# A change to a kernel

A Trainium2 kernel in Tile. Each change is traced through the code before it is run; then its result is given, and at the end why.

## The inputs

From the reference program:

~~~python
D_MODEL = 1024
BATCH = 1
SEQ = 256
DEPTH = 2
HEAD_DIM = 64
ROPE_THETA = 500000.0
ROT_DIM = HEAD_DIM // 4
BLOCK = 128
EPS = 1e-6
NEG = -1e30
DILATED_PATTERNS = ((128, 1), (512, 4), (2048, 16))
A_HEADS_PER_GROUP = 4
A_HEADS = A_HEADS_PER_GROUP * len(DILATED_PATTERNS)
A_WIDTH = A_HEADS * HEAD_DIM
A_OUT = A_HEADS_PER_GROUP * HEAD_DIM
B_HEADS = 4
B_QK_WIDTH = B_HEADS * 2 * HEAD_DIM
B_V_DIM = 2 * HEAD_DIM
B_V_WIDTH = B_HEADS * B_V_DIM
POOL_WINDOWS = (2, 4, 8, 16)
C_GROUPS = len(POOL_WINDOWS)
C_GROUP_DIM = 128
C_WIDTH = C_GROUPS * C_GROUP_DIM
N_BRANCH = 3
OFF_QA = 0
OFF_KA = OFF_QA + A_WIDTH
OFF_VA = OFF_KA + A_WIDTH
OFF_QB = OFF_VA + A_WIDTH
OFF_KB = OFF_QB + B_QK_WIDTH
OFF_VB = OFF_KB + B_QK_WIDTH
OFF_C = OFF_VB + B_V_WIDTH
OFF_G = OFF_C + C_WIDTH
IN_COLS = OFF_G + N_BRANCH * D_MODEL
D_FF = 3584
N_EXPERTS = 8
TOP_K = 2
N_DENSE = (DEPTH + 1) // 2
N_MOE = DEPTH // 2
kernel_name = "hybrid_dilated_diff_pool_moe_block"
~~~

The reference program's inputs, by name, type and shape:

~~~text
x: float32 [1, 256, 1024]
positions: int32 [1, 256]
norm1_g: float32 [2, 1024]
w_in: float32 [2, 1024, 7424]
b_gate: float32 [2, 3, 1024]
diff_lambda: float32 [2, 4, 64]
diff_subln_g: float32 [2, 128]
pool_w: float32 [2, 4, 128, 128]
pool_scale: float32 [2, 512]
w_proj_a: float32 [2, 256, 1024]
w_proj_b: float32 [2, 512, 1024]
w_proj_c: float32 [2, 512, 1024]
w_out: float32 [2, 1024, 1024]
norm2_g: float32 [2, 1024]
ffn_w_gate: float32 [1, 1024, 3584]
ffn_w_up: float32 [1, 1024, 3584]
ffn_w_down: float32 [1, 3584, 1024]
moe_router: float32 [1, 1024, 8]
moe_w_gate: float32 [1, 8, 1024, 3584]
moe_w_up: float32 [1, 8, 1024, 3584]
moe_w_down: float32 [1, 8, 3584, 1024]
final_norm_g: float32 [1024]
~~~

## The kernel

This version passes the check below. Parts that the changes do not touch are left out, as marked.

~~~python
import math
from contextlib import ExitStack
import numpy as np
import concourse.bass as bass
import concourse.tile as tile
from concourse import mybir
from concourse._compat import with_exitstack
F32 = mybir.dt.float32
F32R = mybir.dt.float32r
BF16 = mybir.dt.bfloat16
I32 = mybir.dt.int32
AF = mybir.ActivationFunctionType
OP = mybir.AluOpType
AX = mybir.AxisListType
T, DM, DEPTH, HD = 256, 1024, 2, 64
NT, KD = T // 128, DM // 128
EPS, NEG = 1e-6, -1e30
AH = 12
OFF_QA, OFF_KA, OFF_VA, OFF_QB, OFF_KB, OFF_VB, OFF_C, OFF_G = 0, 768, 1536, 2304, 2816, 3328, 3840, 4352
DFF, NE = 3584, 8
NBF = DFF // 512
POOL_WINDOWS = (2, 4, 8, 16)
DIL = ((128, 1), (512, 4), (2048, 16))
SCALE = HD ** -0.5
PI = math.pi
def _constants():
    parts, off = [], {}
    def put(name, a):
        off[name] = (sum(p.shape[1] for p in parts), a.shape[1])
        parts.append(np.ascontiguousarray(a, dtype=np.float32))
# ... lines 31 to 46 left out
    put("iota", np.tile(np.arange(1, 257), (128, 1)))
    put("tri", i[:, None] < i[None, :])
    put("low", np.tile((np.arange(NE)[None, :] < np.arange(NE)[:, None]).reshape(1, -1), (128, 1)))
    put("inv", np.tile(500000.0 ** (-np.arange(0, 16, 2) / 16.0), (128, 1)))
    return np.concatenate(parts, axis=1), off
def _two_pi_parts(n, bits):
    parts, rest = [], 2 * PI
    for _ in range(n):
        e = math.floor(math.log2(rest)) - bits + 1
        c = math.floor(rest / 2.0 ** e) * 2.0 ** e
        parts.append(c)
        rest -= c
    return parts + [rest]
class Cols:
    def __init__(self, pieces, per):
        self.pieces, self.per = pieces, per
    def at(self, k, i, n=128):
        return [a[:, k % self.per, i * n:(i + 1) * n] for a in self.pieces[k // self.per]]
    def dest(self, k, n, i):
        return [a[:, k % self.per:k % self.per + n, i * 128:(i + 1) * 128] for a in self.pieces[k // self.per]]
@with_exitstack
def trunk(ctx: ExitStack, tc: tile.TileContext, coff, cst, x, positions, norm1_g, w_in, b_gate, diff_lambda,
          diff_subln_g, pool_w, pool_scale, w_proj_a, w_proj_b, w_proj_c, w_out, norm2_g,
          ffn_w_gate, ffn_w_up, ffn_w_down, moe_router, moe_w_gate, moe_w_up, moe_w_down,
          final_norm_g, out, dbg=None):
    nc = tc.nc
    dbg = dbg or {}
    V, S, G, PE = nc.vector, nc.scalar, nc.gpsimd, nc.tensor
    WARM = (14, 10, 5, 8)
    RA, RB, WA, WB, LROPE, LC, TAB = 3, 3, 1, 2, 2, 2, 2
    CAPS = {"tmp": 4, "P": 6, "PT": 3, "A": 2, "B": 2}
    NRAW, NRAW2, NRAW3, NHALF = 3, 5, 5, 6
    cp = ctx.enter_context(tc.tile_pool(name="const", bufs=1))
    wp = ctx.enter_context(tc.tile_pool(name="weights", bufs=1))
    sp = ctx.enter_context(tc.tile_pool(name="state", bufs=1))
    pp = ctx.enter_context(tc.tile_pool(name="psum", bufs=4, space=bass.MemoryType.PSUM))
    ctx.enter_context(tc.manual_schedule())
    def acc():
        return pp.tile([128, 512], F32, tag="acc", name="acc")
    def tmp():
        return pp.tile([128, 512], F32, tag="tmp", name="tmp")
    plan, halves = [], []
    def use(src, fn):
        plan.append(("w", [len(raws)], fn))
        raws.append((src, src.shape[0] // 128, src.shape[1]))
        n = src.shape[0] * src.shape[1] // (128 * 1024)
        halves.extend((len(raws) - 1, h) for h in range(n))
        first.append(len(halves) - n)
    def use_group(srcs, fn):
        ids = []
        for s in srcs:
            use(s, None)
            ids += plan.pop()[1]
        plan.append(("g", ids, fn))
    def do(fn, *a):
        plan.append(("f", fn, a))
    raws, first = [], []
    raw_t, conv_t = {}, {}
    st = {"dma": 0, "conv": 0, "hi": 0, "rate": 2, "half": 0}
    rings = []
    def pump(limit=1 << 30):
        while st["dma"] < min(len(raws), limit):
            u = st["dma"]
            ring = next((q for q in rings if q[3] < q[2]), None)
            if ring is None:
                return
            ring[3] += 1
            src, nk, ncol = raws[u]
            r = ring[0].tile([128, 2048], F32, tag=ring[1], name=ring[1], bufs=ring[2])
            rk, sk = r[:, :nk * ncol].rearrange("p (k c) -> p k c", k=nk), src.rearrange("(k p) c -> p k c", p=128)
            for a, b in ((0, 2), (2, 4)) if limit == 1 else ((0, nk),):
                nc.sync.dma_start(rk[:, a:b], sk[:, a:b])
            raw_t[u] = (r, ring)
            st["dma"] += 1
    def convert_hi(upto):
        while st["hi"] < min(upto, len(halves)):
            u, h = halves[st["hi"]]
            hi = wp.tile([128, 1024], F32R, tag="wh", name="wh", bufs=NHALF)
            S.activation(hi, raw_t[u][0][:, h * 1024:(h + 1) * 1024], AF.Copy)
            conv_t[st["hi"]] = hi
            st["hi"] += 1
    def convert(upto):
        while st["conv"] < min(upto, len(halves)):
            j = st["conv"]
            u, h = halves[j]
            c = raws[u][2]
            convert_hi(j + 1)
            hi = conv_t[j]
            lo = wp.tile([128, 1024], F32R, tag="wl", name="wl", bufs=NHALF)
            V.tensor_tensor(lo, raw_t[u][0][:, h * 1024:(h + 1) * 1024], hi.bitcast(F32), op=OP.subtract)
            conv_t[j] = [t.rearrange("p (k c) -> p k c", c=c) for t in (hi, lo)]
            st["conv"] += 1
            if j + 1 == len(halves) or halves[j + 1][0] != u:
                raw_t.pop(u)[1][3] -= 1
                pump()
    bg = []
    def ready(lag=1, when=None, **holds):
        return lag, when, holds
    def add_bg(name, gen, prio=5):
        it = [name, gen, prio, 0, None, {}, {}]
        bg.append(it)
        bg.sort(key=lambda t: t[2])
        advance(it)
    def advance(it):
        it[5] = it[6]
        try:
            lag, when, holds = next(it[1]) or ready()
            it[3], it[4], it[6] = st["half"] + lag, when, holds
        except StopIteration:
            bg.remove(it)
    def allowed(it, rush=False):
        if it[4] is not None and not it[4]() or not rush and it[3] > st["half"]:
            return False
        return all(n + sum(o[5].get(k, 0) for o in bg if o is not it) <= CAPS[k] for k, n in it[6].items())
    def step_bg():
        st["half"] += 1
        n = st["rate"]
        for it in list(bg):
            if n and allowed(it):
                advance(it)
                n -= 1
    def pending(pre):
        return any(it[0].startswith(pre) for it in bg)
    def finish_bg(name=""):
        while pending(name):
            it = next((it for it in bg if it[0].startswith(name) and allowed(it, True)), None)
            if it is None:
                it = next(it for it in bg if allowed(it, True))
            advance(it)
            st["half"] += 1
    def run_plan():
        for op in plan:
            if op[0] == "f":
                op[1](*op[2])
                continue
            js = [j for u in op[1] for j in range(first[u], first[u + 1] if u + 1 < len(first) else len(halves))]
            if op[0] == "w":
                for h, j in enumerate(js):
                    convert(j + NHALF)
                    op[2](h, *conv_t.pop(j))
                    step_bg()
            else:
                def get(n):
                    convert(js[n] + 1)
                    return conv_t[js[n]]
                op[2](get, js[0])
                for j in js:
                    conv_t.pop(j)
                step_bg()
        for q in (plan, halves, raws, first):
            q.clear()
        st.update(dma=0, conv=0, hi=0)
    def mm3(ps, xh, xl, wh, wl, start, stop):
        PE.matmul(ps, xh, wl, start=start, stop=False)
        PE.matmul(ps, xh, wh, start=False, stop=False)
        PE.matmul(ps, xl, wh, start=False, stop=stop)
    def split(hi, lo, src, scale=None):
        if scale is None:
            S.activation(hi, src, AF.Copy)
            V.tensor_tensor(lo, src, hi.bitcast(F32), op=OP.subtract)
        else:
            S.activation(hi, src, AF.Copy, scale=scale)
            V.scalar_tensor_tensor(lo, src, scale, hi.bitcast(F32), op0=OP.mult, op1=OP.subtract)
    def const(name, lo=0, hi=None):
        o, n = coff[name]
        return cst[:, o + lo:o + (n if hi is None else hi)]
    def load_const(name, eng=None):
        t = cp.tile([128, coff[name][1]], F32, tag=name, name=name)
        nc.sync.dma_start(t, const(name))
        return t
    xt = [sp.tile([128, DM], F32, tag=f"x{i}", name=f"x{i}") for i in range(NT)]
    def bcast(src, n, tag, bufs=1, eng=None, pool=None):
        t = (pool or sp).tile([128, n], F32, tag=tag, name=tag, bufs=bufs)
        nc.sync.dma_start(t, bass.AP(tensor=src.tensor, offset=src.offset, ap=[[0, 128], [1, n]]))
        return t
    def gain(src, eng=None):
        return bcast(src, DM, "gain", eng=eng)
    junk = cp.tile([128, 256], BF16, tag="junk", name="junk")
    V.memset(junk, 0.0)
    def warm(n):
        p = tmp()
        for _ in range(2 * n):
            PE.matmul(p[:, :256], junk[:, :128], junk, start=True, stop=True)
    def small(n, name, dt=F32, bufs=2):
        return sp.tile([128, n], dt, tag=name, name=name, bufs=bufs)
    def rsqrt(ssq, n, mean, mul=1.0, step=lambda: None):
        v = small(n, f"rv{n}")
        V.tensor_scalar(v, ssq[:, 0:n], -0.5 / mean, -0.5 * EPS, op0=OP.mult, op1=OP.add)
# ... lines 235 to 249 left out
    def gained(i, n):
        if n == 0:
            st["y", i] = sp.tile([128, DM], F32, tag="nat", name="nat", bufs=2)
        c = slice(n * 512, (n + 1) * 512)
        V.tensor_tensor(st["y", i][:, c], xt[i][:, c], st["gb"][:, c], op=OP.mult)
    def add(i, n, ps):
        c = slice(n * 512, (n + 1) * 512)
        V.tensor_tensor(xt[i][:, c], xt[i][:, c], ps[n][i], op=OP.add)
    def squares(i, n):
        if (i, n) == (0, 0):
            st["ssq"] = small(2 * NT, "ssq")
            st["sq"] = tmp()
        S.activation(st["sq"], xt[i][:, n * 512:(n + 1) * 512], AF.Square,
                     accum_out=st["ssq"][:, n * 2 + i:n * 2 + i + 1])
    def inv_rms(step=lambda: None):
        q = st["ssq"]
        V.tensor_tensor(q[:, 0:2], q[:, 0:2], q[:, 2:4], op=OP.add)
        step()
        st["r"] = rsqrt(q, NT, DM, step=step)
    def of(r, i):
        return r[:, i:i + 1]
    def transposed(y, i, dst, k0, scale=None, bank=tmp):
        p = bank()
        for k in range(4):
            PE.transpose(p[:, k * 128:(k + 1) * 128], y[:, k * 128:(k + 1) * 128], ident)
        n = min(4, dst.per)
        for k in range(0, 4, n):
            hi, lo = dst.dest(k0 + k, n, i)
            split(hi, lo, p[:, k * 128:(k + n) * 128].rearrange("p (k t) -> p k t", k=n), scale)
    def new_hT():
        return Cols([[sp.tile([128, KD, T], F32R, tag=t, name=t) for t in ("hTh", "hTl")]], KD)
    def pieces(pool, tag, bufs, n):
        return Cols([[pool.tile([128, 2, T], F32R, tag=tag, name="cols", bufs=bufs) for _ in range(2)]
                     for _ in range(n // 2)], 2)
    def begin_T(i, bank=tmp, halves=(0, 1)):
        if i == 0:
            st["hT"] = st["new"]()
        for h in halves:
            transposed(st["y", i][:, h * 512:(h + 1) * 512], i, st["hT"], h * 4, bank=bank)
    def last_group(ps, mm, route=False):
        def fn(get, j):
            hs = [get(n) for n in range(4)]
            convert(j + 5)
            for n in range(2):
                mm(0, n, hs)
            for n in range(2):
                add(0, n, ps)
                gained(0, n)
            convert(j + 6)
            mm(1, 0, hs)
            add(1, 0, ps)
            gained(1, 0)
            begin_T(0)
            if route:
                for n in range(2):
                    squares(0, n)
                squares(1, 0)
                convert_hi(j + 7)
            else:
                convert(j + 7)
            mm(1, 1, hs)
            add(1, 1, ps)
            gained(1, 1)
            if route:
                squares(1, 1)
                begin_T(1, halves=(0,))
            else:
                convert(j + 8)
        return fn
    def table(func):
        t = small(1, "table")
        S.activation(t, ident[:, 0:1], func)
    def first_group(ps, bank, start=False, func=None):
        def mm(i, hs, k, last=False):
            group_mm(ps[i], st["hT"], hs, k * 2, i, k == 0, last)
        def fn(get, j):
            if start:
                hs = [get(n) for n in range(2)]
                mm(0, hs, 0)
                for n in range(2):
                    gained(1, n)
                begin_T(1, bank)
                mm(1, hs, 0)
                hs = [get(n) for n in range(2, 4)]
                mm(0, hs, 2, True)
                convert(j + 5)
                for i in range(NT):
                    for n in range(2):
                        squares(i, n)
                mm(1, hs, 2, True)
            else:
                hs = [get(n) for n in range(3)]
                mm(0, hs, 0)
                hs += [get(3)]
                begin_T(1, bank)
                mm(0, hs[3:], 3, True)
                convert(j + 6)
                for i in range(NT):
                    for n in range(2):
                        squares(i, n)
                mm(1, hs, 0, True)
            if func is not None:
                table(func)
            inv_rms()
            convert(j + 9)
        return fn
    def group_mm(ps, hT, hs, k0, i, start, stop):
        k = k0
        nk = sum(h[0].shape[1] for h in hs)
        for hi, lo in hs:
            for kk in range(hi.shape[1]):
                xh, xl = hT.at(k, i)
                mm3(ps, xh, xl, hi[:, kk], lo[:, kk], start and k == k0, stop and k == k0 + nk - 1)
                k += 1
    trig = {}
    def rope_tables():
# ... lines 366 to 368 left out
        a = cp.tile([128, NT, 8], F32, tag="ang", name="ang")
        for i in range(NT):
            V.tensor_scalar(a[:, i], inv, pos[:, i:i + 1], None, op0=OP.mult)
        n = cp.tile([128, NT, 8], F32, tag="angn", name="angn")
        ni = cp.tile([128, NT, 8], I32, tag="angi", name="angi")
# ... lines 374 to 383 left out
        for nm, sc in (("sin", 1.0), ("half", 0.5)):
            trig[nm] = cp.tile([128, NT, 8], F32, tag=nm, name=nm)
            S.activation(trig[nm], a, AF.Sin, scale=sc)
        yield
        c = cp.tile([128, NT, 8], F32, tag="cos", name="cos")
# ... lines 389 to 391 left out
    def rope(z):
        for i in range(NT):
            zz = z[:, i].rearrange("p (h d) -> p h d", d=HD)
            x1, x2 = zz[:, :, 0:8], zz[:, :, 8:16]
            c = trig["cos"][:, i:i + 1].to_broadcast([128, 8, 8])
            s = trig["sin"][:, i:i + 1].to_broadcast([128, 8, 8])
            t = [mpa.tile([128, 8, 8], F32, tag=f"rt{j}", name=f"rt{j}") for j in range(4)]
            V.tensor_tensor(t[0], x1, c, op=OP.mult)
# ... lines 400 to 404 left out
    def mixer(l):
        L = {}
        lam_init = 0.8 - 0.6 * math.exp(-0.3 * l)
        def mt(shape, tag, bufs=1, dt=F32):
            return (mp if tag in ("qk", "gate") else mpa).tile(shape, dt, tag=tag, name=tag, bufs=bufs)
        def loads():
            if l == 0:
                for g in range(4):
                    nc.sync.dma_start(masks[g], const(f"mask{g}"))
            st["gb"] = gain(norm2_g[l])
            L["pw"] = mt([128, 4, 128], "pw")
            nc.sync.dma_start(L["pw"], pool_w[l].rearrange("g c e -> c g e"))
            L["ps"] = mt([128, 4], "ps")
            for g in range(4):
                nc.sync.dma_start(L["ps"][:, g:g + 1], pool_scale[l, g * 128:(g + 1) * 128].rearrange("(p o) -> p o", o=1))
            L["sg"] = mt([128, 1], "sg")
            nc.sync.dma_start(L["sg"], diff_subln_g[l].rearrange("(p o) -> p o", o=1))
            L["dl"] = bcast(diff_lambda[l].rearrange("a d -> (a d)"), 256, "dl", pool=mpa)
        def lam():
# ... lines 424 to 436 left out
        def z_block(c, n, evac):
            state = {}
            def half(h, hi, lo):
                if h == 0:
                    state["ps"] = [acc(), acc()]
                hT = L["hT"]
                nk = hi.shape[1]
                k0 = state.get("k", 0)
                state["k"] = k0 + nk
                for i in range(NT):
                    group_mm(state["ps"][i][:, :n], hT, [(hi, lo)], k0, i, k0 == 0, k0 + nk == KD)
            def fn(h, hi, lo):
                if "n" not in state:
                    half(0, hi, lo)
                else:
                    half(1, hi, lo)
                state["n"] = 1
                if state["k"] == KD:
                    evac([p[:, :n] for p in state["ps"]])
            if c == 0:
                ps = [None, None]
                def start():
                    ps[:] = [acc(), acc()]
                do(start)
                use_group([w_in[l, kk * 512:(kk + 1) * 512, c:c + n] for kk in range(2)], first_group(ps, tmp, l == 0))
                do(lambda: L.update(hT=st["hT"], r=st["r"]))
                do(lambda: evac(ps))
                return
            for kk in ((0, 1) if n == 512 else (None,)):
                use(w_in[l, kk * 512:(kk + 1) * 512, c:c + n] if kk is not None else w_in[l, :, c:c + n], fn)
        def to_sbuf(dst, ps):
            for i, (d, p) in enumerate(zip(dst, ps)):
                S.activation(d, p, AF.Copy, scale=of(L["r"], i))
        def ev_qk(key, nb):
            def f(ps):
                if L.get("rope", 0) >= 2:
                    finish_bg(f"rope{L['rope'] - 2}")
                z = mt([128, NT, 512], "zq", 2)
                to_sbuf([z[:, 0], z[:, 1]], ps)
                add_bg(f"rope{L.get('rope', 0)}", rope_T(key, nb, z), 1)
                L["rope"] = L.get("rope", 0) + 1
            return f
        def rope_T(key, nb, z):
            yield ready(0, lambda: not pending("tables"))
            rope(z)
            yield ready(LROPE, tmp=1)
# ... lines 483 to 494 left out
        def ev_nat(key, w, c0=0):
            def f(ps):
                if key not in L:
                    if key == "zc":
                        finish_bg("rope3")
                    L[key] = mt([128, NT, w], "zq", 2) if key == "zc" else mt([128, NT, w], key)
                n = ps[0].shape[1]
                to_sbuf([L[key][:, i, c0:c0 + n] for i in range(NT)], ps)
            return f
        def scores(qt, kt, par):
            r = slice(par * 64, par * 64 + 64)
            p = tmp()
            PE.matmul(p[:, 0:128], qt[r, 0:128], kt[r, 0:128], start=True, stop=True)
            PE.matmul(p[:, 128:384], qt[r, 128:256], kt[r, 0:256], start=True, stop=True)
            return p
        def mask_max(p, mask, m0, m1):
            P = mt([128, 384], "P", 6)
            for a, b, m in ((0, 128, m0), (128, 384, m1)):
                V.tensor_tensor_reduce(P[:, a:b], p[:, a:b], mask[:, a:b], 1.0, -3.0e38,
                                       op0=OP.add, op1=OP.max, accum_out=m)
            return P
        def exps(P, nm, ls):
            for (a, b), n_, s_ in zip(((0, 128), (128, 384)), nm, ls):
                S.activation(P[:, a:b], P[:, a:b], AF.Exp, bias=n_, scale=SCALE, accum_out=s_)
        def transpose3(P):
            p = tmp()
            for j in range(3):
                PE.transpose(p[:, j * 128:(j + 1) * 128], P[:, j * 128:(j + 1) * 128], ident)
            return p
        def evac3(p):
            t = mt([128, 384], "PT", 3)
            S.activation(t, p[:, :384], AF.Copy)
            return t
        def attn_a(h):
            yield ready(0, lambda: len(L.get("qa", [])) == 6, tmp=3, A=1)
            pr, par = divmod(h, 2)
            if h == 0:
# ... lines 532 to 539 left out
            P = [mask_max(ps[g], masks[g], m[:, g:g + 1], m[:, 3 + g:4 + g]) for g in range(3)]
            m3 = m.rearrange("p (i g) -> p i g", g=3)
            M = small(2, "aM")
# ... lines 543 to 545 left out
            d = small(6, "ad")
            V.tensor_tensor(d.rearrange("p (i g) -> p i g", g=3), m3, M[:, :, None].to_broadcast([128, 2, 3]), op=OP.subtract)
            yield ready(1, P=3, A=1)
            ls = small(6, "al")
# ... lines 550 to 563 left out
            V.tensor_tensor(c.rearrange("p (i g) -> p i g", g=3), e.rearrange("p (i g) -> p i g", g=3),
                            den[:, :, None].to_broadcast([128, 2, 3]), op=OP.mult)
            yield ready(1, tmp=1, A=1)
            o = tmp()
# ... lines 568 to 583 left out
        def attn_a_tail():
            yield ready(1, lambda: not any(pending(f"A{h}") for h in range(4)), tmp=1)
            L["outA"] = pieces(mp, "qk", 10, 2)
            p = tmp()
            for k in range(2):
                for i in range(NT):
                    PE.transpose(p[:, k * 256 + i * 128:k * 256 + (i + 1) * 128],
                                 L["oa"][:, i, k * 128:(k + 1) * 128], ident)
            yield ready()
            split(*L["outA"].pieces[0], p.rearrange("p (k t) -> p k t", k=2))
        def pool_c():
# ... lines 595 to 599 left out
            for g2 in range(2):
                p = tmp()
                for j in range(2):
# ... lines 603 to 606 left out
                    PE.matmul(p[:, j * 256 + 128:j * 256 + 256], cc[0], b[:, 128:256], start=True, stop=False)
                    PE.matmul(p[:, j * 256 + 128:j * 256 + 256], cc[1], b[:, 256:384], start=False, stop=True)
                yield ready()
                d = mt([128, 512], "gate", 12)
# ... lines 611 to 613 left out
                for j in range(2):
                    g = g2 * 2 + j
                    PE.matmul(p[:, j * 256:(j + 1) * 256], L["pw"][:, g], d[:, j * 256:(j + 1) * 256], start=True, stop=True)
                yield ready(1, lambda: L["nA"] == 4)
                hi, lo = pieces(mp, "qk", 10, 2).pieces[0]
                L["outC"].pieces.append([hi, lo])
                for j in range(2):
                    g = g2 * 2 + j
                    split(hi[:, j], lo[:, j], p[:, j * 256:(j + 1) * 256], L["ps"][:, g:g + 1])
                if g2 == 0:
                    yield ready(tmp=1)
        def attn_b(h):
            yield ready(0, lambda: not pending("rope"), tmp=2, B=1)
            if "ob" not in L:
                L["ob"] = mt([128, NT, 512], "zq", 2)
# ... lines 629 to 633 left out
            P = [mask_max(ps[c], masks[3], m[:, 2 * c:2 * c + 1], m[:, 2 * c + 1:2 * c + 2]) for c in range(2)]
# ... lines 635 to 656 left out
            v = L["vb"][:, :, h * 128:(h + 1) * 128]
            PE.matmul(o[:, 0:128], pt[:, 0:128], v[:, 0], start=True, stop=True)
            PE.matmul(o[:, 128:256], pt[:, 128:256], v[:, 0], start=True, stop=False)
            PE.matmul(o[:, 128:256], pt[:, 256:384], v[:, 1], start=False, stop=True)
            yield ready()
            S.activation(L["ob"][:, :, h * 128:(h + 1) * 128], o[:, :256].rearrange("p (i d) -> p i d", i=2), AF.Copy)
        def attn_b_tail():
            yield ready(1, lambda: not any(pending(f"B{h}") for h in range(4)))
            ssq = small(8, "bssq")
            scr = mt([128, 128], "bscr")
# ... lines 667 to 673 left out
            for i in range(NT):
                o = L["ob"][:, i].rearrange("p (h d) -> p h d", h=4)
                V.tensor_tensor(o, o, r[:, i * 4:i * 4 + 4][:, :, None].to_broadcast([128, 4, 128]), op=OP.mult)
            yield ready(1, tmp=1)
            L["outB"] = pieces(mp, "qk", 10, 4)
            for b in range(2):
# ... lines 680 to 684 left out
                yield ready()
                split(*L["outB"].pieces[b], p.rearrange("p (j t) -> p j t", j=2), L["sg"])
                if b == 0:
                    yield ready(tmp=1)
        def bias_load(n, g):
            L["bias", n, g] = bcast(b_gate[l, g, n * 512:(n + 1) * 512], 512, "bias", 2, pool=mp)
        def ev_gate(n, g):
            def f(ps):
                for i in range(NT):
                    t = mt([128, 512], "gate", 12)
                    V.scalar_tensor_tensor(t, ps[i], of(L["r"], i), L["bias", n, g], op0=OP.mult, op1=OP.add)
                    S.activation(t, t, AF.Tanh, scale=0.5)
                    L["gate", n, g, i] = t
            return f
        def proj(n, g, w, key, alloc, mid=None):
            state = {"k": 0}
            nk = w.shape[1] // 128
            def fn(h, hi, lo):
                if h == 0:
                    state["ps"] = [alloc(), alloc()]
                for i in range(NT):
                    for kk in range(hi.shape[1]):
                        k = state["k"] + kk
                        xh, xl = L[key].at(k, i)
                        mm3(state["ps"][i], xh, xl, hi[:, kk], lo[:, kk], k == 0, k == nk - 1)
                state["k"] += hi.shape[1]
                if state["k"] < nk:
                    if mid is not None:
                        mid[0](*mid[1:])
                    return
                for i in range(NT):
                    t = L["gate", n, g, i]
                    if g == 2:
                        if n == 0:
                            L["mix", i] = sp.tile([128, DM], F32, tag="nat", name="nat", bufs=2)
                        V.scalar_tensor_tensor(L["mix", i][:, n * 512:(n + 1) * 512], t, 1.0, state["ps"][i],
                                               op0=OP.add, op1=OP.mult)
                    else:
                        V.scalar_tensor_tensor(t, t, 1.0, state["ps"][i], op0=OP.add, op1=OP.mult)
                        mx = L["mix", i][:, n * 512:(n + 1) * 512]
                        V.tensor_tensor(mx, mx, t, op=OP.add)
            use(w[l, :, n * 512:(n + 1) * 512], fn)
        def mixT(n):
            if n == 0:
                L["mT"] = new_hT()
            for i in range(NT):
                transposed(L["mix", i][:, n * 512:(n + 1) * 512], i, L["mT"], n * 4, 0.5)
        for b in range(3):
            z_block(b * 512, 512, ev_qk("qa", b))
            if b == 0:
                do(loads)
                do(lambda: add_bg("lam", lam(), 1))
                if l == DEPTH - 1:
                    do(router_loads)
# ... lines 739 to 742 left out
        def start_a():
            for h in range(4):
                add_bg(f"A{h}", attn_a(h), 3)
            add_bg("Atail", attn_a_tail(), 3)
            st["rate"] = RA
        def start_b():
            for h in range(4):
                add_bg(f"B{h}", attn_b(h), 4)
            add_bg("Btail", attn_b_tail(), 4)
            st["rate"] = RB
# ... lines 753 to 756 left out
        z_block(OFF_C, 512, ev_nat("zc", 512))
        do(lambda: add_bg("C", pool_c(), 2))
        do(start_b)
        order = [(n, g) for n in range(2) for g in (2, 0, 1)]
# ... lines 761 to 779 left out
        W = {}
        def out_fn(kk, n):
            def fn(h, hi, lo):
                if kk == 0 and h == 0:
                    W[n] = [acc(), acc()]
                for i in range(NT):
                    group_mm(W[n][i], L["mT"], [(hi, lo)], kk * 4 + h * 2, i, kk == 0 and h == 0, False)
            return fn
        use(ws[0:512, 0:512], out_fn(0, 0))
        do(mixT, 1)
        use(ws[0:512, 512:1024], out_fn(0, 1))
        Wp = [None, None]
        do(lambda: Wp.__setitem__(slice(0, 2), [W[0], W[1]]))
        if l == 0:
            do(lambda: st.update(new=lambda: pieces(mp, "qk", 10, KD)))
        def mm(i, n, hs):
            group_mm(Wp[n][i], L["mT"], hs[2 * n:2 * n + 2], 4, i, False, True)
        use_group([ws[512:1024, n * 512:(n + 1) * 512] for n in range(2)], last_group(Wp, mm, l == DEPTH - 1))
    def ffn(wg, wu, wd):
        F = {}
        def gate_up(key, w, b, mid=None):
            state = {"k": 0}
            def fn(h, hi, lo):
                if state["k"] == 0:
                    F[key] = [tmp(), tmp()]
                k0 = state["k"]
                for i in range(NT):
                    group_mm(F[key][i], st["hT"], [(hi, lo)], k0, i, k0 == 0, k0 + 2 == KD)
                state["k"] += 2
            for kk in range(2):
                use(w[kk * 512:(kk + 1) * 512, b * 512:(b + 1) * 512], fn)
                if kk == 0 and mid is not None:
                    do(*mid)
        def act(b):
            F["a"] = []
            for i in range(NT):
                s = mp.tile([128, 512], F32, tag="gate", name="gate", bufs=12)
                S.activation(s, F["g"][i], AF.Silu, scale=of(st["r"], i))
                a = mp.tile([128, 512], F32, tag="gate", name="gate", bufs=12)
                V.scalar_tensor_tensor(a, F["u"][i], of(st["r"], i), s, op0=OP.mult, op1=OP.mult)
                F["a"].append(a)
        def aT(b):
            F["aT", b] = pieces(mp, "gate", 12, 4)
            for i in range(NT):
                transposed(F["a"][i], i, F["aT", b], 0)
        def down(b, mid=None):
            for n in range(2):
                if n and mid is not None:
                    do(*mid)
                def fn(h, hi, lo, n=n):
                    if b == 0 and h == 0:
                        F["y", n] = [acc(), acc()]
                    for i in range(NT):
                        group_mm(F["y", n][i], F["aT", b], [(hi, lo)], h * 2, i, b == 0 and h == 0, False)
                use(wd[b * 512:(b + 1) * 512, n * 512:(n + 1) * 512], fn)
        gs = [None, None]
        def start():
            F["g"] = [tmp(), tmp()]
            gs[:] = F["g"]
        do(start)
        use_group([wg[kk * 512:(kk + 1) * 512, 0:512] for kk in range(2)], first_group(gs, acc, func=AF.Silu))
        for b in range(NBF):
            if b == 1:
                do(lambda: st.update(gb=gain(norm1_g[1])))
            if b:
                gate_up("g", wg, b, (aT, b - 1))
            gate_up("u", wu, b)
            do(act, b)
            if b:
                down(b - 1, (aT, b) if b == NBF - 1 else None)
        b = NBF - 1
        Y = [None, None]
        do(lambda: Y.__setitem__(slice(0, 2), [F["y", 0], F["y", 1]]))
        do(lambda: st.update(new=new_hT))
        def mm(i, n, hs):
            group_mm(Y[n][i], F["aT", b], hs[2 * n:2 * n + 2], 0, i, False, True)
        use_group([wd[b * 512:(b + 1) * 512, n * 512:(n + 1) * 512] for n in range(2)], last_group(Y, mm))
    def router_loads():
        R["wr"] = small(KD * NE, "wr", bufs=1)
        nc.sync.dma_start(R["wr"].rearrange("p (k e) -> p k e", e=NE), moe_router[0].rearrange("(k p) e -> p k e", p=128))
        for n in ("tri", "low", "iota"):
            R[n] = load_const(n)
    def router_consts():
        R["r"] = cp.tile([128, KD, 2, NE], F32R, tag="rr", name="rr")
        split(R["r"][:, :, 0], R["r"][:, :, 1], R["wr"].rearrange("p (k e) -> p k e", e=NE))
        tri = cp.tile([128, 128], BF16, tag="trib", name="trib")
        V.tensor_copy(tri, R["tri"])
        R["tri"] = tri
        R["one"] = cp.tile([128, 128], BF16, tag="oneb", name="oneb")
        V.memset(R["one"], 1.0)
    def open_ring():
        mpa_cm.__exit__(None, None, None)
        E["cm1"] = tc.tile_pool(name="ring", bufs=1, side="right")
        rings.append([E["cm1"].__enter__(), "raw2", NRAW2, 0])
        pump()
    def open_moe():
        mp_cm.__exit__(None, None, None)
        E["cm"] = tc.tile_pool(name="moe", bufs=1)
        E["p"] = E["cm"].__enter__()
        hT = Cols([[E["p"].tile([128, KD, T], F32R, tag="raw3", name="h2T", bufs=NRAW3) for _ in range(2)]], KD)
        st["new"] = lambda: hT
        E["ring"] = [E["p"], "raw3", NRAW3, 2]
        rings.append(E["ring"])
        pump()
    def route():
        low, trib, oneb = R["low"], R["tri"], R["one"]
        selb = ep.tile([128, NT, NE], BF16, tag="selb", name="selb")
        gate = ep.tile([128, NT, NE], F32, tag="gates", name="gates")
        posm = ep.tile([128, NT, NE], F32, tag="posm", name="posm")
        sel, lg, rank = (ep.tile([128, NT, NE], F32, tag=n, name=n) for n in ("sel", "lg", "rank"))
        lgp = tmp()
        def logits(i):
            for k in range(KD):
                for j, x in enumerate(st["hT"].at(k, i)):
                    PE.matmul(lgp[:, i * 16:i * 16 + 16], x, R["r"][:, k].rearrange("p a e -> p (a e)"),
                              start=k == 0 and j == 0, stop=k == KD - 1 and j == 1)
        def top2():
            p = lgp[:, :NT * 16].rearrange("p (i a e) -> p i a e", i=NT, a=2)
            V.tensor_copy(lg, p[:, :, 0])
            yield
            V.tensor_tensor(lg, lg, p[:, :, 1], op=OP.add)
            yield
            rows = lg[:, :, None, :].to_broadcast([128, NT, NE, NE])
            cols = lg[:, :, :, None].to_broadcast([128, NT, NE, NE])
            gt = ep.tile([128, NT, NE, NE], F32, tag="gt", name="gt")
            ge = ep.tile([128, NT, NE, NE], F32, tag="ge", name="ge")
            V.tensor_tensor(ge, rows, cols, op=OP.is_equal)
            V.tensor_tensor(gt, rows, cols, op=OP.is_gt)
            for i in range(NT):
                V.tensor_tensor(ge[:, i], ge[:, i], low.rearrange("p (a b) -> p a b", a=NE), op=OP.mult)
            yield
            V.tensor_tensor(gt, gt, ge, op=OP.add)
            yield
            V.tensor_reduce(rank, gt, axis=AX.X, op=OP.add)
            yield
            V.tensor_scalar(selb, rank, 1.5, None, op0=OP.is_lt)
            yield
            V.tensor_copy(sel, selb)
        logits(0)
        begin_T(1, halves=(1,))
        logits(1)
        warm(WARM[1])
        convert(st["hi"])
        E["ring"][3] -= 2
        chain = top2()
        inv_rms(lambda: next(chain, None))
        for _ in chain:
            pass
        pos_p = tmp()
        cnt_p = tmp()
        PE.matmul(pos_p[:, 0:NE], trib, selb[:, 0], start=True, stop=True)
        PE.matmul(pos_p[:, NE:2 * NE], oneb, selb[:, 0], start=True, stop=False)
        PE.matmul(pos_p[:, NE:2 * NE], trib, selb[:, 1], start=False, stop=True)
        PE.matmul(cnt_p[:, 0:NE], oneb, selb[:, 0], start=True, stop=False)
        PE.matmul(cnt_p[:, 0:NE], oneb, selb[:, 1], start=False, stop=True)
        warm(WARM[2])
        V.scalar_tensor_tensor(posm.rearrange("p i e -> p (i e)"), pos_p[:, :NT * NE], 1.0,
                               sel.rearrange("p i e -> p (i e)"), op0=OP.add, op1=OP.mult)
        R["h"] = [st["y", i] for i in range(NT)]
        R["gate"], R["posm"], R["lg"], R["sel"], R["r"] = gate, posm, lg, sel, st["r"]
        R["cntp"] = cnt_p
    def scale_h():
        for i in range(NT):
            for n in range(2):
                y = R["h"][i][:, n * 512:(n + 1) * 512]
                S.activation(y, y, AF.Copy, scale=of(R["r"], i))
                yield
        st["gb"] = gain(final_norm_g)
    def count():
        mx = small(1, "cmax", bufs=1)
        V.tensor_reduce(mx, R["cntp"][:, 0:NE], axis=AX.X, op=OP.max)
        R["cnt"] = small(1, "cnti", I32, bufs=1)
        V.tensor_copy(R["cnt"], mx)
    def gates():
        lg, sel, gate, r = R["lg"], R["sel"], R["gate"], R["r"]
        m = small(NT, "gm")
        V.tensor_reduce(m, lg, axis=AX.X, op=OP.max)
        V.scalar_tensor_tensor(m, m, -1.0, r[:, 0:NT], op0=OP.mult, op1=OP.mult)
        yield
        ex = small(NT * NE, "gex").rearrange("p (i e) -> p i e", i=NT)
        for i in range(NT):
            S.activation(ex[:, i], lg[:, i], AF.Exp, bias=of(m, i), scale=of(r, i))
        table(AF.Silu)
        yield
        V.tensor_tensor(ex, ex, sel, op=OP.mult)
        d = small(NT, "gd")
        V.tensor_reduce(d, ex, axis=AX.X, op=OP.add)
        V.reciprocal(d, d)
        V.tensor_tensor(gate, ex, d[:, :, None].to_broadcast([128, NT, NE]), op=OP.mult)
    def moe(base, wg, wu, wd):
        def one_hot(e, r=None):
            X = R.setdefault(e, {}) if r is None and base == 0 and e == 0 else R.update({e: {}}) or R[e]
            X["P"] = [ep.tile([128, 128], F32, tag=f"P{i}", name=f"P{i}") for i in range(NT)]
            for i in range(NT):
                args = (None, OP.is_equal) if r is None else (of(r, i), OP.is_equal, OP.mult)
                V.tensor_scalar(X["P"][i], R["iota"][:, base:base + 128], R["posm"][:, i, e:e + 1], *args)
        def gather(e):
            X = R[e]
            xg = sp.tile([128, 2, KD, 128], F32R, tag="hTh", name="xg")
            X["xg"] = Cols([[xg[:, 0], xg[:, 1]]], KD)
            for q in range(2):
                p = tmp()
                for k in range(4):
                    kk = q * 4 + k
                    for i in range(NT):
                        PE.matmul(p[:, k * 128:(k + 1) * 128], R["h"][i][:, kk * 128:(kk + 1) * 128], X["P"][i],
                                  start=i == 0, stop=i == NT - 1)
                split(xg[:, 0, q * 4:q * 4 + 4], xg[:, 1, q * 4:q * 4 + 4], p.rearrange("p (k s) -> p k s", k=4))
        def slots2(e):
            yield ready(1, lambda: not pending("gates"), tmp=2)
            X = R[e]
            p = tmp()
# ... lines 992 to 997 left out
            X["PT"] = ep.tile([128, T], F32R, tag="PT", name="PT")
# ... lines 999 to 1001 left out
        def gate_up(e, key, w, b, mid=None):
            state = {"k": 0}
            def fn(h, hi, lo):
                X = R[e]
                if state["k"] == 0:
                    X[key] = tmp()
                k0 = state["k"]
                group_mm(X[key], X["xg"], [(hi, lo)], k0, 0, k0 == 0, k0 + 2 == KD)
                state["k"] += 2
            for kk in range(2):
# ... lines 1012 to 1014 left out
        def act(e, b):
            X = R[e]
            s = ep.tile([128, 512], F32, tag="s", name="s", bufs=1)
            S.activation(s, X["g"], AF.Silu)
            V.tensor_tensor(s, s, X["u"], op=OP.mult)
            X["a"] = s
        def aT(e, b):
            X = R[e]
            X["aT", b] = Cols([[ep.tile([128, 4, 128], F32R, tag=f"aT{j}", name=f"aT{j}", bufs=2) for j in range(2)]], 4)
            transposed(X["a"], 0, X["aT", b], 0)
        def down(e, b, mid=None):
            for n in range(2):
                if n and mid is not None:
                    do(*mid)
                def fn(h, hi, lo, n=n):
                    X = R[e]
                    if b == 0 and h == 0:
                        X["y", n] = acc()
                    group_mm(X["y", n], X["aT", b], [(hi, lo)], h * 2, 0, b == 0 and h == 0, b == NBF - 1 and h == 1)
                use(wd[e, b * 512:(b + 1) * 512, n * 512:(n + 1) * 512], fn)
        def scale(e, n):
            X = R[e]
            if n == 0:
                ys = sp.tile([128, 2, 2, 512], F32R, tag="hTl", name="ys")
                X["ys"] = [ys[:, 0], ys[:, 1]]
            split(X["ys"][0][:, n], X["ys"][1][:, n], X["y", n], X["sg"])
        def scatter(e, n, i):
            X = R[e]
            p = tmp()
            for j in range(2):
                PE.matmul(p, X["PT"][:, i * 128:(i + 1) * 128], X["ys"][j][:, n], start=j == 0, stop=j == 1)
            V.tensor_tensor(xt[i][:, n * 512:(n + 1) * 512], xt[i][:, n * 512:(n + 1) * 512], p, op=OP.add)
        def combine(e):
            for n in range(2):
                scale(e, n)
                yield
            for n in range(2):
                for i in range(NT):
                    yield
                    scatter(e, n, i)
        def last_half(e, n):
            for i in range(NT):
                scatter(e, n, i)
        here = len(halves)
        do(lambda: one_hot(0, R["r"] if base == 0 else None))
        do(gather, 0)
        if base == 0:
            do(one_hot, 0)
            do(lambda: convert(here + NHALF))
            do(lambda: add_bg("gates", gates()))
            do(lambda: add_bg("h2", scale_h(), 4))
            do(count)
        seq = [(e, b) for e in range(NE) for b in range(NBF)]
        for j, (e, b) in enumerate(seq):
            gate_up(e, "g", wg[e], b, (aT, *seq[j - 1]) if j else None)
            gate_up(e, "u", wu[e], b)
            do(act, e, b)
            if b == 4:
                do(lambda e=e: add_bg("slots", slots2(e)))
            more = e + 1 < NE
            if b == NBF - 2 and more:
                do(one_hot, e + 1)
            if j:
                down(*seq[j - 1], (gather, e + 1) if b == NBF - 1 and more else None)
                if b == 0:
                    do(lambda e=e: add_bg(f"S{e}", combine(e - 1)))
                if b == 3:
                    do(finish_bg)
        do(aT, *seq[-1])
        e = NE - 1
        down(*seq[-1], (scale, e, 0))
        do(last_half, e, 0)
        do(scale, e, 1)
        do(last_half, e, 1)
    mp_cm = tc.tile_pool(name="mix", bufs=1)
    mp = mp_cm.__enter__()
    mpa_cm = tc.tile_pool(name="attn", bufs=1, side="right")
    mpa = mpa_cm.__enter__()
    masks = []
    for g in range(4):
        masks.append(mpa.tile([128, 384], F32, tag=f"mask{g}", name=f"mask{g}"))
    R, E = {}, {}
    class Late:
        def __getattr__(self, n):
            return getattr(E["p"], n)
    ep = Late()
    def begin():
        warm(WARM[0])
        for n in range(2):
            gained(0, n)
        st.update(new=new_hT)
        begin_T(0)
        warm(WARM[3])
        add_bg("tables", rope_tables(), 0)
    do(begin)
    mixer(0)
    ffn(ffn_w_gate[0], ffn_w_up[0], ffn_w_down[0])
    mixer(1)
    do(route)
    moe(0, moe_w_gate[0], moe_w_up[0], moe_w_down[0])
    rings.append([wp, "raw", NRAW, 0])
    nc.sync.dma_start(xt[0], x[0, 0:128])
    ident = load_const("ident", nc.sync)
    st["gb"] = gain(norm1_g[0], nc.sync)
    pump(1)
    nc.sync.dma_start(xt[1], x[0, 128:256])
    inv = load_const("inv")
    posi = cp.tile([128, NT], I32, tag="posi", name="posi")
    for i in range(NT):
        nc.sync.dma_start(posi[:, i:i + 1], positions[0, i * 128:(i + 1) * 128].rearrange("(p o) -> p o", o=1))
    pump()
    run_plan()
    most = nc.values_load(R["cnt"][0:1, 0:1], min_val=0, max_val=T)
    with tc.If(most > 128):
        moe(128, moe_w_gate[0], moe_w_up[0], moe_w_down[0])
        pump()
        run_plan()
    ssq = small(2 * NT, "fssq", bufs=1)
    ys = [sp.tile([128, DM], F32, tag="nat", name="nat", bufs=2) for _ in range(NT)]
    for n in range(2):
        c = slice(n * 512, (n + 1) * 512)
        S.activation(ys[0][:, c], xt[0][:, c], AF.Square, accum_out=ssq[:, n * 2:n * 2 + 1])
        V.tensor_tensor_reduce(ys[1][:, c], xt[1][:, c], xt[1][:, c], 1.0, 0.0, op0=OP.mult, op1=OP.add,
                               accum_out=ssq[:, n * 2 + 1:n * 2 + 2])
    V.tensor_tensor(ssq[:, 0:2], ssq[:, 0:2], ssq[:, 2:4], op=OP.add)
    r = rsqrt(ssq, NT, DM)
    for i in range(NT):
        for n in range(2):
            c = slice(n * 512, (n + 1) * 512)
            V.scalar_tensor_tensor(ys[i][:, c], xt[i][:, c], r[:, i:i + 1], st["gb"][:, c], op0=OP.mult, op1=OP.mult)
            nc.sync.dma_start(out[0, i * 128:(i + 1) * 128, c], ys[i][:, c])
    E["cm1"].__exit__(None, None, None)
    E["cm"].__exit__(None, None, None)
_INS = ["x", "positions", "norm1_g", "w_in", "b_gate", "diff_lambda", "diff_subln_g", "pool_w", "pool_scale",
        "w_proj_a", "w_proj_b", "w_proj_c", "w_out", "norm2_g", "ffn_w_gate", "ffn_w_up", "ffn_w_down",
        "moe_router", "moe_w_gate", "moe_w_up", "moe_w_down", "final_norm_g"]
def kernel(**inputs):
    import concourse.bacc as bacc
    from concourse.bass_utils import run_bass_kernel_spmd
    nc = bacc.Bacc("TRN2", target_bir_lowering=False, num_devices=1)
    arrays, args = {}, []
    cst, coff = _constants()
    for name in _INS:
        a = np.ascontiguousarray(inputs[name])
        arrays[f"in_{name}"] = a
        args.append(nc.dram_tensor(f"in_{name}", a.shape, mybir.dt.from_np(a.dtype), kind="ExternalInput").ap())
    arrays["in_const"] = cst
    c = nc.dram_tensor("in_const", cst.shape, mybir.dt.from_np(cst.dtype), kind="ExternalInput").ap()
    args.append(nc.dram_tensor("out_x", (1, T, DM), F32, kind="ExternalOutput").ap())
# ... lines 1164 to 1168 left out
~~~

## The check

Each version is built for the chip and then run in the instruction-level simulator with its race detector on. The run must end, and the outputs must be finite and agree with the reference within bounds. A version can fail by a data race, a semaphore race, a deadlock, NaN or inf, wrong values, a read of memory that it has not written, or a refusal by the build. The simulator fills memory that was never written with NaN and refuses most reads of bytes that still belong to an earlier tile. Tile gives a tile its slot at its first write; tiles of one tag take their slots in the order in which the code first writes them, while other ready work may be reordered; a deadlock over slots is found when the kernel is built.

## Change 1, to the kernel above

~~~diff
--- before.py
+++ after.py
@@ -281,11 +281,11 @@
     def pieces(pool, tag, bufs, n):
         return Cols([[pool.tile([128, 2, T], F32R, tag=tag, name="cols", bufs=bufs) for _ in range(2)]
                      for _ in range(n // 2)], 2)
-    def begin_T(i, bank=tmp, halves=(0, 1)):
+    def begin_T(i, bank=tmp, halves=(0, 1), raw=False):
         if i == 0:
             st["hT"] = st["new"]()
         for h in halves:
-            transposed(st["y", i][:, h * 512:(h + 1) * 512], i, st["hT"], h * 4, bank=bank)
+            transposed((xt[i] if raw else st["y", i])[:, h * 512:(h + 1) * 512], i, st["hT"], h * 4, bank=bank)
     def last_group(ps, mm, route=False):
         def fn(get, j):
             hs = [get(n) for n in range(4)]
@@ -299,7 +299,7 @@
             mm(1, 0, hs)
             add(1, 0, ps)
             gained(1, 0)
-            begin_T(0)
+            begin_T(0, raw=route)
             if route:
                 for n in range(2):
                     squares(0, n)
@@ -309,11 +309,11 @@
                 convert(j + 7)
             mm(1, 1, hs)
             add(1, 1, ps)
-            gained(1, 1)
             if route:
                 squares(1, 1)
-                begin_T(1, halves=(0,))
+                begin_T(1, halves=(0,), raw=True)
             else:
+                gained(1, 1)
                 convert(j + 8)
         return fn
     def table(func):
@@ -857,11 +857,16 @@
     def router_loads():
         R["wr"] = small(KD * NE, "wr", bufs=1)
         nc.sync.dma_start(R["wr"].rearrange("p (k e) -> p k e", e=NE), moe_router[0].rearrange("(k p) e -> p k e", p=128))
+        R["g"] = small(KD, "gT", bufs=1)
+        for k in range(KD):
+            nc.sync.dma_start(R["g"][:, k:k + 1], norm2_g[1, k * 128:(k + 1) * 128].rearrange("(p o) -> p o", o=1))
         for n in ("tri", "low", "iota"):
             R[n] = load_const(n)
     def router_consts():
         R["r"] = cp.tile([128, KD, 2, NE], F32R, tag="rr", name="rr")
-        split(R["r"][:, :, 0], R["r"][:, :, 1], R["wr"].rearrange("p (k e) -> p k e", e=NE))
+        w = R["wr"].rearrange("p (k e) -> p k e", e=NE)
+        V.tensor_tensor(w, w, R["g"][:, :, None].to_broadcast([128, KD, NE]), op=OP.mult)
+        split(R["r"][:, :, 0], R["r"][:, :, 1], w)
         tri = cp.tile([128, 128], BF16, tag="trib", name="trib")
         V.tensor_copy(tri, R["tri"])
         R["tri"] = tri
@@ -881,7 +886,7 @@
         E["ring"] = [E["p"], "raw3", NRAW3, 2]
         rings.append(E["ring"])
         pump()
-    def route():
+    def route(j0):
         low, trib, oneb = R["low"], R["tri"], R["one"]
         selb = ep.tile([128, NT, NE], BF16, tag="selb", name="selb")
         gate = ep.tile([128, NT, NE], F32, tag="gates", name="gates")
@@ -916,7 +921,8 @@
             yield
             V.tensor_copy(sel, selb)
         logits(0)
-        begin_T(1, halves=(1,))
+        begin_T(1, halves=(1,), raw=True)
+        gained(1, 1)
         logits(1)
         warm(WARM[1])
         convert(st["hi"])
@@ -933,6 +939,7 @@
         PE.matmul(cnt_p[:, 0:NE], oneb, selb[:, 0], start=True, stop=False)
         PE.matmul(cnt_p[:, 0:NE], oneb, selb[:, 1], start=False, stop=True)
         warm(WARM[2])
+        convert_hi(j0 + NHALF - 1)
         V.scalar_tensor_tensor(posm.rearrange("p i e -> p (i e)"), pos_p[:, :NT * NE], 1.0,
                                sel.rearrange("p i e -> p (i e)"), op0=OP.add, op1=OP.mult)
         R["h"] = [st["y", i] for i in range(NT)]
@@ -1057,6 +1064,8 @@
                 scatter(e, n, i)
         here = len(halves)
         do(lambda: one_hot(0, R["r"] if base == 0 else None))
+        if base == 0:
+            do(lambda: convert(here + NHALF - 1))
         do(gather, 0)
         if base == 0:
             do(one_hot, 0)
@@ -1110,7 +1119,7 @@
     mixer(0)
     ffn(ffn_w_gate[0], ffn_w_up[0], ffn_w_down[0])
     mixer(1)
-    do(route)
+    do(route, len(halves))
     moe(0, moe_w_gate[0], moe_w_up[0], moe_w_down[0])
     rings.append([wp, "raw", NRAW, 0])
     nc.sync.dma_start(xt[0], x[0, 0:128])
~~~

### Trace

**Step 1. The diff, hunk by hunk.**
- `begin_T`: new `raw` flag; the transposes read `xt[i]` instead of `st["y", i]`.
- `last_group`: `begin_T(0, raw=route)`; `gained(1, 1)` moves to the else branch; the route branch transposes half 0 of `xt[1]`.
- `router_loads`: new tile `gT`, [128, 8] F32 in `sp`, filled by eight DMAs from `norm2_g[1]`.
- `router_consts`: `wr` multiplied in place by `gT`, then split.
- `route(j0)`: half 1 of `xt[1]` transposed raw, then `gained(1, 1)`; later `convert_hi(j0 + NHALF - 1)` (tag `wh`).
- `moe`: `convert(here + NHALF - 1)` before `gather` (tags `wh`, `wl`, raw rings).
- Plan: `do(route, len(halves))`.

**Step 2. Who calls `begin_T` and reads `hT`.** `first_group` calls `begin_T(1, bank)`, so `raw` is False and layer 0's FFN and both mixers still take gained activations. `ffn` passes no `route`, and mixer 0 gives `l == DEPTH - 1` as False. Only mixer 1's end is raw, for all of its parts: `i=0` with both halves, `i=1` half 0, and `i=1` half 1 in `route`. No mixed `hT` results. Does anything beyond the router read that `hT`? `gather` reads `R["h"]`, and the experts read `X["xg"]`. Only `logits` reads `st["hT"]`. `xt[i]` is F32 [128, 1024], as `nat` is, so the transpose's operands keep their shape and dtype. Closed.

**Step 3. Arithmetic of the router.** Before, the logit was the sum over d of (x·g)[d]·w[d,e]; now it is x[d]·(g·w)[d,e]. `R["g"][:, k:k+1]` holds `norm2_g[1, k*128+p]`, and `wr` is loaded by `"(k p) e -> p k e"`, so element (p, k) names the same d. `st["gb"] = gain(norm2_g[l])` with l = 1 is the same row. The row scale r is still applied in `gates` by `scale=of(r, i)` and in `m`, and ranking is unchanged by a positive row scale. Does fp32 reassociation matter? It shifts a logit by about 1e-7 relative; only a near tie could flip a rank. Both operands are still split hi/lo and all four products are formed by the 16-column matmul pairs. Closed apart from a tiny tie risk.

**Step 4. `gained(1, 1)` moved.** `squares(1, 1)` reads `xt[1]`, not y. `y[1]` columns 512 to 1023 are now written in `route`, from `xt[1]` and `st["gb"]`. Is `gb` still norm2? The next gain load is in `scale_h`, added after `route`. `R["h"] = [st["y", i] ...]` follows `gained(1, 1)`, and `gather` comes later, so every byte of y is written before its first read. `gained(1, 0)` created the `nat` tile, so n = 1 allocates nothing. The later `scatter` writes to `xt` come after these tracked reads. Closed by `gained(1, 1)` standing before `R["h"]`.

**Step 5. `gT` and `wr`.** Eight DMAs write columns 0 to 7 on 128 partitions, covering all 32 bytes per partition. The source form is that of the `pool_scale` load. `router_loads` sets `R["g"]`; the call of `router_consts` is in left-out lines, but it already needs `R["wr"]` from the same function. Does another entry overwrite `R["g"]`? The experts' `X["g"]` lives inside `R[e]`, a different dict. The multiply has two SBUF inputs, both starting at partition 0, output F32, in place at identical addresses. `split(..., w)` emits afterwards, so ScalarE and VectorE reads depend on the multiply. Closed.

**Step 6. The value of `j0`.** The whole plan is built before `run_plan`, which clears lists only at its end. `do(route, len(halves))` evaluates directly before `moe(0, ...)`, which sets `here = len(halves)` with nothing added between. So j0 = here. The last group has two 512 × 512 sources, two halves each: halves j to j+3, hence j0 = j+4.

**Step 7. Conversion counts by hand.** In `last_group` with route: `get` gives conv = j+4, then `convert(j + 5)` and `convert(j + 6)`, then `convert_hi(j + 7)`. So conv = j0+2 and hi = j0+3. In `route`, `convert(st["hi"])` brings conv to j0+3. The new `convert_hi(j0 + 5)` makes hi tiles j0+3 and j0+4. The live future `wh` tiles are j0 to j0+4, five of six. These reuse the slots of j0-3 and j0-2, whose last matmuls and lo subtractions were emitted in `last_group`. No wait points forward.

**Step 8. Raw data for the new hi tiles.** Each MoE source gives two halves: unit 0 holds j0, j0+1; unit 1 holds j0+2, j0+3; unit 2 holds j0+4, j0+5. Could `raw_t` lack unit 2? Completing unit 0 calls `pump()`; the three-slot `raw` ring alone allows units 1, 2 and 3 outstanding, and the other rings add more. Unit 1 is popped only after its second half's lo, and conv stands at j0+3, so half j0+3's raw tile is still held. Closed.

**Step 9. The new `convert(here + 5)`.** It emits lo for j0+3 and j0+4; `convert_hi` inside is a no-op. Unit 1 completes and `pump()` runs, now before `gather`. Do its DMAs need the `raw3` slots of `hT`? `E["ring"][3] -= 2` follows both `logits` calls, so the readers are already emitted. `wl` holds j0 to j0+4, five of six. The following `convert(here + NHALF)` adds one of each, six of six, and the first use calls `convert(j0 + 6)`, which does nothing until tiles are popped. No slot cycle. In the second `moe` neither new call is made.

**Step 10. PSUM.** The `tmp` allocations keep their order and number: `transposed` takes one per call, `st["sq"]` and `lgp` are unchanged. `convert_hi` touches no PSUM; it sits before the `posm` read of `pos_p`, which it cannot block beyond time.

**Step 11. Space.** Growth is 32 bytes per partition in `sp`. The Trainium skill's SBUF page gives about 208 KiB usable, 212,992 bytes. In the MoE phase the printed large tiles sum as follows: weights 73,728; state 36,864; rings 81,920; expert tiles near 13,700; constants near 4,400. That is about 210,600, plus small tiles. Several small tags lie in left-out lines (`slots2`, `rsqrt`, `lam`), so the exact total cannot be formed. The margin is thin. This residue is not fully closed.

**Step 12. Weighing.** No missing write, reordered slot or undefined name was found. The riskiest new access is the raw-tile read by `convert_hi(j0 + NHALF - 1)`, closed by the `pump()` after unit 0 and by the pop that happens only after the lo of a unit's second half. Remaining doubts are 32 bytes of space and a near tie in routing. The forecast is that the version passes.

Verdict before the run: it passes the check (chance of passing: 87 in 100).

### Result

The version passed the check.

## Why change 1 passed

A near version deadlocked:

~~~text
DeadlockException: Deadlock detected!
Tile wh_6735 (needed by I-6736, InstActivation from kernel.py::125) is waiting for a slot of tag 'wh' (without tag= or offset=, a tile's tag is its name) of pool 'weights' (bufs=6); all of that tag's slots are held by wh_6506, wh_6551, wh_6591, wh_6729, wh_6731, wh_6733.
Tile raw2_6785 (needed by I-6786, InstDMACopy from kernel.py::118) is waiting for a slot of tag 'raw2' (without tag= or offset=, a tile's tag is its name) of pool 'ring' (bufs=5); all of that tag's slots are held by raw2_6324, raw2_6326, raw2_6490, raw2_6555, raw2_6748.
[cut]
~~~

From that version to this one:

~~~diff
--- before.py
+++ after.py
@@ -887,5 +887,5 @@
         rings.append(E["ring"])
         pump()
-    def route():
+    def route(j0):
         low, trib, oneb = R["low"], R["tri"], R["one"]
         selb = ep.tile([128, NT, NE], BF16, tag="selb", name="selb")
@@ -940,5 +940,5 @@
         PE.matmul(cnt_p[:, 0:NE], oneb, selb[:, 1], start=False, stop=True)
         warm(WARM[2])
-        convert_hi(st["hi"] + 6)
+        convert_hi(j0 + NHALF - 1)
         V.scalar_tensor_tensor(posm.rearrange("p i e -> p (i e)"), pos_p[:, :NT * NE], 1.0,
                                sel.rearrange("p i e -> p (i e)"), op0=OP.add, op1=OP.mult)
@@ -1120,5 +1120,5 @@
     ffn(ffn_w_gate[0], ffn_w_up[0], ffn_w_down[0])
     mixer(1)
-    do(route)
+    do(route, len(halves))
     moe(0, moe_w_gate[0], moe_w_up[0], moe_w_down[0])
     rings.append([wp, "raw", NRAW, 0])
~~~

The place most easily broken is ScalarE's queue just before `gather`. At that point `convert(st["hi"])` has left both counters at j0+3, so `wh` holds halves j0, j0+1 and j0+2. None can be freed yet: their matmuls are the first expert's, and those need `X["xg"]`, which `gather` fills through `split` and its `S.activation`.

`convert_hi(j0 + NHALF - 1)` stops at j0+5. It adds tiles j0+3 and j0+4, so five of the six slots are held. `convert(here + NHALF)` later adds the sixth.

The near version's `convert_hi(st["hi"] + 6)` stops at j0+9 and asks for six tiles on top of three. The message matches: the slots are held by three older tiles, wh_6506, wh_6551, wh_6591, and three consecutive ones, wh_6729, wh_6731, wh_6733. The request wh_6735, for I-6736, is the fourth new tile, half j0+6. It needs half j0's slot. That activation precedes the `split` in `gather` on ScalarE, so the release waits behind the request.

The raw2_6785 wait is likely a consequence, since the stalled work also keeps raw tiles alive. The deciding rule is the message's six slots, set by `NHALF` in the code, together with ScalarE's written order, which `tc.manual_schedule()` in the code fixes.

On a chip. No chip run of this version is shown, and a pass in the simulator leaves that open.

The trace in hindsight. The forecast was right. Steps 6, 7 and 9 decided it: j0 = j+4, counters at j0+3, five of six `wh` tiles after the new call, six after `convert(here + NHALF)`. The near version's message confirms the three tiles held beforehand. Step 7 is false in its route to the counters, though its totals stand. The `out_fn` halves before `last_group` already call `convert(j + NHALF)` for each half, the last of them for half j-1, so `conv` is j+5 on entry. `get` and `convert(j + 5)` then do nothing, and the lo subtractions of halves j0-3 and j0-2 were emitted before `last_group`, not in it. Step 12 ranked the raw-tile read as riskiest, while the near run broke first on the `wh` slot count, which steps 7 and 9 had already closed. The pass settles step 11's open space total and, for this test's inputs, step 3's near-tie doubt. Step 5 left the call of `router_consts` to left-out lines, and step 11 could not count small tags there.

To carry over. When conversions are hoisted ahead of the work that frees their slots, count the tiles already live and check that the absolute stopping index stays within the tag's `bufs` past the first unconsumed tile; a relative bound adds to what is already held.
